# A change to a kernel

A Trainium2 kernel in raw Bass. Each change is traced through the code before it is run; then its result is given, and at the end why.

## The inputs

From the reference program:

~~~python
D_MODEL = 1024
BATCH = 1
SEQ = 512
DEPTH = 2
CHUNK = 64
HEAD_DIM = 64
ROPE_THETA = 10000.0
RMS_EPS = 1e-6
A_Q_HEADS = 8
A_KV_HEADS = 2
A_WINDOW = 128
A_WINDOW_CHUNKS = A_WINDOW // CHUNK
B_HEADS = 4
B_LEFT_CHUNKS = 8
REL_CLIP = 128
C_HEADS = 4
C_BLOCK = 128
D_FF = 2816
CONV_WIDTH = 3
A_Q = A_Q_HEADS * HEAD_DIM
A_KV = A_KV_HEADS * HEAD_DIM
B_HD = B_HEADS * HEAD_DIM
C_HD = C_HEADS * HEAD_DIM
IN_SPLITS = [A_Q, A_KV, A_KV, B_HD, B_HD, B_HD, C_HD, C_HD, C_HD, C_HEADS]
N_IN = sum(IN_SPLITS)
N_BRANCH = 3
kernel_name = "hybrid_gated_swa_chunkrel_fox_convglu"
_drawn_inputs = setup_inputs
def setup_inputs(seed: int = 0) -> dict:
    key = jax.random.key(seed)
    ks = jax.random.split(key, 20)
    f32 = jnp.float32
    def nrm(k, shape, scale):
        return jax.random.normal(k, shape, f32) * scale
    L = DEPTH
    return {
        "x": nrm(ks[0], (BATCH, SEQ, D_MODEL), 1.0),
        "norm1_g": 1.0 + nrm(ks[1], (L, D_MODEL), 0.02),
        "w_in": nrm(ks[2], (L, D_MODEL, N_IN), D_MODEL ** -0.5),
        "b_f": 3.0 + nrm(ks[3], (L, C_HEADS), 0.5),
        "sinks": nrm(ks[4], (L, A_Q_HEADS), 0.5),
        "rel_bias": nrm(ks[5], (L, B_HEADS, 2 * REL_CLIP + 1), 0.1),
        "w_gate": nrm(ks[6], (L, D_MODEL, N_BRANCH * D_MODEL), D_MODEL ** -0.5),
        "b_gate": nrm(ks[7], (L, N_BRANCH * D_MODEL), 0.02),
        "w_br_a": nrm(ks[8], (L, A_Q, D_MODEL), A_Q ** -0.5),
        "w_br_b": nrm(ks[9], (L, B_HD, D_MODEL), B_HD ** -0.5),
        "w_br_c": nrm(ks[10], (L, C_HD, D_MODEL), C_HD ** -0.5),
        "w_out": nrm(ks[11], (L, D_MODEL, D_MODEL), D_MODEL ** -0.5),
        "norm2_g": 1.0 + nrm(ks[12], (L, D_MODEL), 0.02),
        "w_up": nrm(ks[13], (L, D_MODEL, 2 * D_FF), D_MODEL ** -0.5),
        "conv_w": nrm(ks[14], (L, CONV_WIDTH, 2 * D_FF), CONV_WIDTH ** -0.5),
        "conv_b": nrm(ks[15], (L, 2 * D_FF), 0.02),
        "w_down": nrm(ks[16], (L, D_FF, D_MODEL), D_FF ** -0.5),
        "final_g": 1.0 + nrm(ks[17], (D_MODEL,), 0.02),
    }
def setup_inputs(seed=0):
    import zlib
    import numpy as np
    out = dict(_drawn_inputs(seed))
    spreads = {}
    factors = {'norm1_g': 5.404,
     'sinks': 8.0,
     'rel_bias': 6.722,
     'b_gate': 8.0,
     'norm2_g': 2.786,
     'final_g': 2.873}
    for name, (base, spread) in spreads.items():
        noise = np.random.default_rng([zlib.crc32(name.encode()), seed]).standard_normal(out[name].shape)
        drawn = base * np.exp(spread * noise) if base else spread * noise
        out[name] = __import__('jax').numpy.asarray(drawn.astype(out[name].dtype))
    for name, factor in factors.items():
        out[name] = (out[name] * factor).astype(out[name].dtype)
    return out
~~~

## The kernel

This version passes the check below. Parts that the changes do not touch are left out, as marked.

~~~python
from contextlib import ExitStack
import concourse.bass as bass
import numpy as np
from concourse import mybir
F32 = mybir.dt.float32
F32R = mybir.dt.float32r
ACT = mybir.ActivationFunctionType
ALU = mybir.AluOpType
P = 128
L = 2
S = 512
D = 1024
C = D // P
T = S // P
HD = 64
Q_SCALE = HD ** -0.5
EPS = 1e-6
A_PAIRS, B_PAIRS, C_PAIRS = 4, 2, 2
PAIRS = A_PAIRS + B_PAIRS + C_PAIRS
REL_CLIP = 128
D_FF = 2816
FF = D_FF // P
# ... lines 23 to 28 stand in the diff
LOWEST = -3e38
WARM = 19
RAW = 4
SPL = 2
SLOT = 8 * P
WIN = [("win", i) for i in range(10)] + [("vg", j) for j in range(C // 2)] + [("win", i) for i in range(10, 14)]
GATES = [u for b in range(3) for p in range(C // 2)
         for u in (("gate", b, 2 * p), ("gate", b, 2 * p + 1), ("proj", b, p))]
WOUT = [("wout", m) for m in range(C)]
MIX = WIN + GATES + WOUT
# ... lines 39 to 44 left out
Q_WIN = {0: 0, 1: 1, 2: 2, 3: 3, 6: 4, 7: 5, 10: 6, 11: 7}
# ... lines 46 to 59 left out
STEPS = A_STEPS + [(p, t, s) for p in range(A_PAIRS, PAIRS) for t in range(T) for s in range(2)]
# ... lines 61 to 77 left out
def groups_of_mixer():
    ahead, inside, g = {}, {}, 0
    for u, unit in enumerate(MIX):
# ... lines 81 to 90 left out
        n = {"proj": 2, "vg": T}.get(unit[0], 1)
        inside[u] = list(range(g, g + n))
        g += n
    return ahead, inside, g
AHEAD, INSIDE, GMIX = groups_of_mixer()
NBANK = 4
assert GMIX % NBANK == 0 and NMIX % SPL == 0 and NUP % RAW == 0 and NDOWN % RAW == 0
Q_A11, Q_S2, Q_A12, Q_A22 = range(4)
H2 = S // 2
LAST_W = {"p1": 0, "p5": S, "p6": 2 * S, "p4": 3 * S, "p2": 0, "p3": S, "p7": 2 * S}
LAST_X = {"p1": 0, "p6": H2, "p5": 2 * H2, "p4": 3 * H2, "p2": 0, "p7": H2, "p3": 2 * H2}
SPLITS_1 = ("w01", "x01", "x2", "w23", "x3")
# ... lines 103 to 109 stand in the diff
    before = min(q, KP) * len(SPLITS_1) + max(0, q - KP) * len(SPLITS_2)
    return before + splits_of(q).index(what) + 1
def order_of(q):
    return SECOND_PASS if q >= KP else FIRST_ENDS if q == KP - 1 else FIRST_PASS
def product_at(q, x):
    before = min(q, KP) * len(FIRST_PASS) + max(0, q - KP) * len(SECOND_PASS)
    return before + order_of(q).index(x) + 1
FOLDS = [(x, t) for x in ("u", "v") for t in range(2)]
LATE_FOLDS = [("v22", t) for t in range(2)]
END_FOLDS = [(x, t) for t in range(2) for x in ("c21", "c22")]
FOLD_AT = {x: i + 1 for i, x in enumerate(FOLDS + LATE_FOLDS + END_FOLDS)}
COPIES = [(x, t) for x in ("w", "u", "v", "c21") for t in range(2)]
# ... lines 122 to 127 stand in the diff
    parts = {}
    parts["ident"] = np.eye(P)
    parts["mean"] = np.full((P, P), 1.0 / D)
    parts["mask_b"] = np.where(j[:, :P] // chunk <= i // chunk, 0.0, NEG)
    parts["mask_c"] = np.concatenate([np.zeros((P, S - P)), np.where(j[:, :P] <= i, 0.0, NEG)], 1)
    frow = np.zeros((P, 5))
    for f in range(4):
        for part in range(2):
            frow[F_ROW[f] + 2 + part, f] = -1.0
            frow[F_ROW[f] + part, 4] = 1.0
# ... lines 138 to 174 left out
def build(nc, A):
    with ExitStack() as ctx:
# ... lines 177 to 195 left out
        v = sb("v", [P, 5, T, P])
# ... lines 197 to 227 left out
        stat = sb("stat", [P, 2, T])
        rt_col = sb("rt_col", [P, T])
# ... lines 230 to 236 left out
        x_in = q[:, :, :].rearrange("p c s -> p (c s)").rearrange("p (t d) -> p t d", t=T)
        out_st = x_in
# ... lines 239 to 241 left out
        y_sum = [[prob[t][:, :] for t in range(T)], [rel[:, t, :] for t in range(T)]]
        y_left = [y_sum[0][t] for t in range(T)]
        y_right = [y_sum[1][t] for t in range(T)]
        y_gained = [out_st[:, t, 0:S] for t in range(T)]
        gain_row, junk = tab[:, :, :].rearrange("p i s -> p (i s)"), tmp[0][:, :]
# ... lines 247 to 295 left out
        bank_of = {"p1": bank_s, "p5": [bank_t, bank_y], "p6": bank[0:2], "p4": bank[2:4],
                   "p2": bank_s, "p3": [bank_t, bank_y], "p7": bank[0:2]}
        for t in range(2):
            y_left[t] = bank_of["p2"][t][:, :]
# ... lines 300 to 348 left out
        v_mm = signal("v_mm", T - 1)
# ... lines 350 to 393 left out
        last_l = sem("last_l")
        last_p = sem("last_p")
        tile_a = sem("tile_a")
        copied = sem("copied")
        fold = sem("fold")
# ... lines 399 to 406 left out
        fin_yg = sem("fin_yg")
        fin_yp = sem("fin_yp")
        fin_root = sem("fin_root")
        fin_rec = sem("fin_rec")
        gain_row_in = sem("gain_row_in")
        o_fin_v = sem("o_fin_v")
        o_fin_a = sem("o_fin_a")
        o_fin_p = sem("o_fin_p")
        stored = sem("stored")
        past_wait = {e: sem(f"past_wait_{e}") for e in ("sp", "dve", "pool", "act")}
# ... lines 417 to 421 left out
        def cpar(l, chunk, what):
            return conv[:, dsl(l * (2 * FF * 4) + chunk * 4 + what, 1)]
# ... lines 424 to 430 left out
        for n_, u_ in enumerate(MIX):
            for kind_, c_, g_ in AHEAD[n_]:
                freed[g_] = (v_done, c_) if kind_ == "v" else freed[g_ - NBANK]
            for i_, g_ in enumerate(INSIDE[n_]):
# ... lines 435 to 445 left out
        def last_to(q_, what, part):
            ops = (x_ops if what[0] == "x" else w_ops)[slot_of(q_)][part]
            n = H2 if what[0] == "x" else S
            first, after = {"01": (0, 2), "23": (2, 4), "2": (2, 3), "3": (3, 4)}[what[1:]]
            return ops[:, first * n:after * n]
        def last_from(q_, what):
            if what[0] == "w":
                at = {"w01": 0, "w23": 2 * S, "w2": 2 * S}[what]
                return raw_last[q_ % 3][:, at:at + (S if what == "w2" else 2 * S)]
            if q_ < KP:
                return {"x01": x_quarter(q_, Q_A11, 2), "x2": s1_of(q_), "x3": x_quarter(q_, Q_A22)}[what]
            return x_quarter(q_ - KP, *(Q_A12, 2) if what == "x01" else (Q_A11,))
# ... lines 458 to 469 left out
        def _(sp):
            sp.dma_start(first[:, :], A["first"]).then_inc(half_in, 16)
            def load_x(c):
                sp.dma_start(h[:, c, :], A["x"][:, c, :]).then_inc(x_in_s[c], 16)
            load_x(1)
            load_x(3)
            sp.dma_start(raw[:, 0, SLOT // 2:SLOT], A["w_in"][0, 0, :, SLOT // 2:SLOT]).then_inc(raw_in[0], 16)
            for c in range(4, C):
                load_x(c)
            def weights(l, n):
                u = MIX[n]
                if u[0] == "win":
                    return A["w_in"][l, u[1]]
                if u[0] == "vg":
                    return A["w_v"][l, u[1]]
                if u[0] == "gate":
                    return A["w_gate"][l, u[1] * C + u[2]]
                if u[0] == "proj":
                    return A[("w_br_a", "w_br_b", "w_br_c")[u[1]]][l, u[2]]
                return A["w_out"][l, u[1]]
            def load_second():
                for i in range(2):
                    cols = slice(i * (SLOT // 2), (i + 1) * (SLOT // 2))
                    sp.dma_start(raw[:, 1, cols], A["w_in"][0, 1, :, cols]).then_inc(raw_in[1] if i else second_in, 16)
# ... lines 494 to 497 left out
            def load_next_first(l):
                sp.wait_ge(w_lo.sem, w_lo.at(l, UNITS - RAW))
                sp.dma_start(raw[:, 0, :], A["w_in"][l + 1, 0]).then_inc(raw_in[0], 16)
            def load_up(l, f, s, chunk):
                back = RAW if not isinstance(f, int) or f >= 2 else 2
                wait_alone(sp, "sp", w_lo.sem, w_lo.at(l, NMIX + f - back))
                sp.dma_start(raw[:, s, :], A["w_up"][l, dsl(chunk, 1)].rearrange("u p n -> p (u n)")).then_inc(raw_in[s], 16)
# ... lines 505 to 508 left out
            def load_down(l, half):
                cols = HALVES[half] // 2 * P
                for u, m, part in down_order(half):
# ... lines 512 to 514 left out
                    sp.dma_start(raw[:, s, 0:cols], A[f"w_down{half}"][l, 2 * m + part]).then_inc(raw_in[s], 16)
            def load_layer_head(l):
                sp.wait_ge(scores.sem, scores.at(l, -1))
                sp.dma_start(tab[:, :, :], A["rotary"]).then_inc(tab_in, 16)
                sp.wait_ge(wf_s.sem, wf_s.at(l, -1))
                sp.dma_start(wf[:, :, :], A["w_f"][l]).then_inc(wf_in, 16)
                sp.wait_ge(gate_t.sem, gate_t.at(l, -1))
                sp.dma_start(small[:, :], A["small"][l]).then_inc(small_in, 16)
# ... lines 523 to 532 left out
            def load_rel(l):
                sp.wait_ge(s_neg.sem, s_neg.at(l, -1))
                sp.dma_start(rel[:, :, :], A["rel"][l]).then_inc(relrow_in, 16)
            def load_down_last(l):
                for q_ in range(2 * KP):
# ... lines 538 to 541 left out
                    else:
                        sp.wait_ge(last_l, split_at(q_ - 3, "w23" if q_ - 3 < KP else "w01"))
                    to = raw_last[q_ % 3]
                    p = q_ % KP
                    if q_ < KP:
                        sp.dma_start(to[:, 0:S], A["w_last1"][p, :, 0:S]).then_inc(last_in[q_ % 3], 16)
                        sp.wait_ge(staged_out, 16 * p + 16)
                        sp.dma_start(to[:, S:4 * S], A["w_sums"][p, :, 0:3 * S]).then_inc(last_in[q_ % 3], 16)
                    else:
                        sp.dma_start(to[:, 2 * S:3 * S], A["w_sums"][p, :, 3 * S:4 * S]).then_inc(last_in[q_ % 3], 16)
                        sp.dma_start(to[:, 0:2 * S], A["w_last2"][p]).then_inc(last_in[q_ % 3], 16)
                    if q_ == KP:
                        sp.dma_start(gain_row, A["gain_row"]).then_inc(gain_row_in, 16)
            for l in range(L):
                for n in range(NMIX):
# ... lines 557 to 560 left out
                    if l == 0 and n == 2:
                        sp.dma_start(consts[:, :], A["consts"]).then_inc(const_in, 16)
# ... lines 563 to 568 left out
                    if (l, n) == (L - 1, STAGE_UNIT - 4):
                        sp.wait_ge(scores.sem, scores.at(l, NSTEP - 1))
                        sp.dma_start(staged[0][:, 0:4 * S], A["w_last1"][0]).then_inc(staged_in, 16)
                for half in range(1 if l == L - 1 else 2):
                    for j in range(2):
                        load_up_pair(l, half, j, j)
                    with sp.Fori(1, KP if l == L - 1 else HALVES[half] // 2) as it:
                        for jj in range(2):
                            load_up_pair(l, half, it * 2 + jj, jj)
                    if l == L - 1:
                        load_down_last(l)
                    else:
# ... lines 581 to 591 stand in the diff
            mm = nc.tensor.matmul
            pe.sem_inc(used.sem, used.head)
            pe.sem_inc(turned.sem, turned.head)
            pe.sem_inc(pv.sem, pv.head)
            pe.sem_inc(scores.sem, scores.head)
            pe.sem_inc(v_turn.sem, v_turn.head)
            def split_mm(out, col, s, xhi, xlo, start, stop, m=P):
                a, b = whi[:, s, col:col + m], wlo[:, s, col:col + m]
                mm(out, a, xhi, start=start, stop=False)
                mm(out, a, xlo, start=False, stop=False)
# ... lines 602 to 685 left out
            def pair_pv(l, p):
# ... lines 687 to 689 left out
                pe.wait_ge(v_done.sem, v_done.at(l, T))
                for t in range(T):
# ... lines 692 to 710 left out
            def turn_v(l, c, out):
                pe.wait_ge(qkv.sem, qkv.at(l, [i for i in V_WIN if V_WIN[i] == c][0]))
                for t in range(T):
                    last = nc.tensor.transpose(out[:, t * P:(t + 1) * P], vt[:, t * P:(t + 1) * P], ident[:, :])
                return last
            def ahead(l, n):
                if n == F_AT[l]:
# ... lines 718 to 720 left out
                    for c in range(C):
                        for t in range(T):
# ... lines 723 to 736 left out
            def mixer_tiles(u):
                if u[0] == "vg":
                    return [(t, c * S, hg[:, 0, 2 * u[1] + c, t * P:(t + 1) * P], hg[:, 1, 2 * u[1] + c, t * P:(t + 1) * P],
                             u[1] == 0 and c == 0, u[1] == C // 2 - 1 and c == 1) for t in range(T) for c in range(2)]
# ... lines 741 to 748 left out
            def mixer_unit(l, n):
# ... lines 750 to 759 left out
                for i, (gi, col, xhi, xlo, start, stop) in enumerate(tiles):
# ... lines 761 to 799 left out
            def up_pair(l, half, j, jj, first):
                f = UP0[half] + 2 * j
                for i in range(2):
                    pe.wait_ge(w_lo.sem, w_lo.at(l, NMIX + f + i))
                    lead = first and half == 0
                    if not isinstance(j, int) or j >= 2:
                        before = (hp, 2 * (PAIR0[half] + j) + i - NBANK)
                    else:
                        before = (h_mid if half else h_new, C - NBANK + 2 * j + i)
                    up_unit(l, i, before, 2 * jj + i, first=lead and i == 0)
# ... lines 810 to 841 left out
            def down_last(l):
# ... lines 843 to 845 left out
                turn_residual(bank_of["p5"], 4, 0)
                for q_ in range(2 * KP - 2):
                    for x in order_of(q_):
                        pe.wait_ge(last_l, split_at(q_, NEEDS[x]))
                        if q_ == 0 and x in ("p6", "p4"):
                            pe.wait_ge(hp.sem, hp.at(l, NUP - 3 if x == "p6" else NUP - 1))
                        if q_ == 0 and x == "p4":
                            pe.wait_ge(fin_diff, 3)
                            turn_residual(bank_of["p4"], 0, 2)
                        for t in range(2):
                            if q_ == KP and x == "p3":
                                pe.wait_ge(fold, FOLD_AT[("v", t)])
                            elif q_ == KP:
                                pe.wait_ge(copied, COPY_AT[("u" if x == "p7" else "w", t)])
                            last = tile(q_, x, t, (q_, x) == (0, "p6"), q_ == KP - 1)
                            if q_ == KP - 1 and t == 0:
                                last.then_inc(tile_a, 1)
                        last.then_inc(last_p, 1)
                ends = (2 * KP - 2, 2 * KP - 1)
                for x in SECOND_PASS:
                    for t in range(2):
                        for q_ in ends:
                            pe.wait_ge(last_l, split_at(q_, NEEDS[x]))
# ... lines 869 to 894 left out
        def _(act):
# ... lines 896 to 898 left out
            def split_hi(l, n, s, r, arrived, cols):
                act.wait_ge(raw_in[r], arrived)
                act.wait_ge(used.sem, used.at(l, n - SPL))
                fn(whi[:, s, 0:cols], raw[:, r, 0:cols], ACT.Copy).then_inc(w_hi.sem, 1)
# ... lines 903 to 906 left out
            def gained_hi(m, row, ready):
                act.wait_ge(h_new.sem, ready)
                fn(hg[:, 0, m, :], h[:, m, :], ACT.Copy, scale=gain(row, m)).then_inc(hg_hi.sem, 1)
# ... lines 910 to 922 left out
            def sum_hi(l, e):
                act.wait_ge(ssum_done.sem, ssum_done.at(l, e * C - 1))
                fn(ssum_r[:, 0, :], ssum[:, :], ACT.Copy).then_inc(ssum_hi.sem, 1)
# ... lines 926 to 928 left out
            def load_x(c):
                act.dma_start(h[:, c, :], A["x"][:, c, :]).then_inc(x_in_s[c], 16)
# ... lines 931 to 934 left out
            def first_hi(c):
                act.wait_ge(x_in_s[c], 16)
                fn(hg[:, 0, c, :], h[:, c, :], ACT.Copy, scale=gain(0, c)).then_inc(hg_hi.sem, 1)
# ... lines 938 to 943 left out
            fn(whi[:, 0, 0:SLOT // 2], first[:, 0:SLOT // 2], ACT.Copy).then_inc(half_hi, 1)
            for c in range(C):
                first_hi(c)
                if c == 3:
                    act.wait_ge(raw_in[0], 16)
                    fn(whi[:, 0, SLOT // 2:SLOT], raw[:, 0, SLOT // 2:SLOT], ACT.Copy).then_inc(w_hi.sem, 1)
            act.dma_start(conv[:, :], A["conv"]).then_inc(late_in, 16)
# ... lines 951 to 954 left out
            def forget_exp(l):
                act.wait_ge(f_abs.sem, f_abs.at(l, 0))
                fn(f_aux[0:4, :], f_aux[0:4, :], ACT.Exp, scale=-1.0).then_inc(f_exp.sem, 1)
# ... lines 958 to 960 left out
            def forget_hi(l):
                act.wait_ge(f_sum.sem, f_sum.at(l, 0))
                fn(f_part[0], f_cum[0:4, :], ACT.Copy).then_inc(f_hi.sem, 1)
            def split_qk_hi(l, item):
# ... lines 965 to 968 left out
                if kind == "qa":
                    fn(qa_rows(c, 0), q[:, c, :].rearrange("p (c n) -> p c n", n=CHUNK), ACT.Copy).then_inc(qk_hi.sem, 1)
                elif kind == "ka":
                    fn(ka_st[:, s, 0, :], k[:, 0, :], ACT.Copy, scale=own_half[:, s:s + 1]).then_inc(qk_hi.sem, 1)
                elif kind == "q":
                    if c >= A_PAIRS + B_PAIRS:
                        fn(fq[r, 2 * (c - A_PAIRS - B_PAIRS) + s, :], q[r, c, :], ACT.Copy)
                    fn(q_st[c][r, s, :], q[r, c, :], ACT.Copy).then_inc(qk_hi.sem, 1)
                else:
                    fn(k_st(c, s)[to * HD:(to + 1) * HD, 0, :], k[r, c, :], ACT.Copy).then_inc(qk_hi.sem, 1)
# ... lines 979 to 996 left out
            def step_copy(l, i):
                w, at = width(i), turned_at(i)
                act.wait_ge(turned.sem, turned.at(l, i))
                if i < NA:
                    if i % 4 == 0:
                        act.wait_ge(pv.sem, pv.at(l, max(-1, i // 4 - 2)))
                    fn(probT[:, :, at:at + P], pair(bank_t[:, 0:w]), ACT.Copy).then_inc(p_t.sem, 1)
# ... lines 1004 to 1006 left out
                fn(probT[:, i % 2, at:at + w], bank_t[:, 0:w], ACT.Copy).then_inc(p_t.sem, 1)
            def branch_hi(l, p):
                act.wait_ge(pv.sem, pv.at(l, p))
                if p < A_PAIRS:
                    fn(branch_a(p, 0), pair(bank_y[:, :]), ACT.Copy).then_inc(y_hi.sem, 1)
                    return
                fn(act2[:, p, 0, :], bank_y[:, :], ACT.Copy).then_inc(y_hi.sem, 1)
# ... lines 1014 to 1022 left out
            def rotate(l, n):
# ... lines 1024 to 1027 left out
                scale = Q_SCALE if n in Q_WIN else 1.0
                for r in range(4):
                    src, sign = (r + 1, -scale) if r % 2 == 0 else (r - 1, scale)
                    last = fn(rot[n % 2][32 * r:32 * r + 32, :], bank[g % 4][32 * src:32 * src + 32, :], ACT.Copy, scale=sign)
                last.then_inc(rotated.sem, 1)
            def merged_hi(l, m):
                act.wait_ge(summed.sem, summed.at(l, 2 * C + m))
                fn(act2[:, MERGED_AT[m], 0, :], acc[m], ACT.Copy, scale=0.5).then_inc(m_hi.sem, 1)
            def after(l, n):
# ... lines 1037 to 1039 left out
                if u[0] == "gate":
# ... lines 1041 to 1045 left out
                    fn(t[:, :], t[:, :], ACT.Tanh, scale=0.5, bias=gate_b[:, e:e + 1]).then_inc(gate_t.sem, 1)
# ... lines 1047 to 1052 left out
            def conv_tap2(l, i, jj, pair):
# ... lines 1054 to 1058 left out
                fn(cv[i][jj], hpad[i][jj][:, 2:HP], ACT.Identity, scale=cpar(l, i * FF + pair, 2),
                   bias=cpar(l, i * FF + pair, 3)).then_inc(tap2.sem, 1)
            def up_pair(l, half, j, jj, before, store=None):
# ... lines 1062 to 1064 left out
                if before:
# ... lines 1066 to 1068 left out
                if before or half == 1:
                    split_hi_ffn(l, f + 1, 2 * jj + 1, SLOT)
                if before:
                    gated(l, half, j - 1, 1 - jj)
            def gated(l, half, j, jj):
                pair = PAIR0[half] + j
                conv_tap2(l, 1, jj, pair)
                act.wait_ge(tap0.sem, tap0.at(l, 2 * pair))
                fn(th[jj], cv[0][jj], ACT.Silu).then_inc(silu.sem, 1)
                if l == L - 1:
                    return
                act.wait_ge(glu.sem, glu.at(l, pair))
                fn(act2[:, dsl(j, 1), 0, :].rearrange("p c s -> p (c s)"), th[jj], ACT.Copy).then_inc(glu_hi.sem, 1)
            def residual_in():
                act.wait_ge(fin_tr, 1)
                for t in range(2):
                    fn(y_sum[1][2 + t], bank_s[t][:, :], ACT.Copy).then_inc(fin_res, 1)
# ... lines 1086 to 1096 stand in the diff
                    act.wait_ge(used.sem, used.at(l, NMIX + NUP - 1))
                if what[0] == "w":
                    act.wait_ge(last_in[q_ % 3], 32 * (q_ // 3 + 1))
                elif first and what != "x3":
                    act.wait_ge(pair_sum, 2 * q_ + 2)
                elif first:
                    act.wait_ge(glu.sem, glu.at(l, 2 * q_ + 1))
                elif what == "x01":
                    act.wait_ge(x_sums, q_ - KP + 1)
                if (q_, what) == (0, "x01"):
                    act.wait_ge(staged_out, 16 * KP)
                fn(last_to(q_, what, 0), last_from(q_, what), ACT.Copy).then_inc(last_h, 1)
            def load_staged(p):
                wait_alone(act, "act", staged_out, 16 * p)
                act.dma_start(staged[1][:, 0:4 * S], A["w_last1"][dsl(p, 1)].rearrange("u p n -> p (u n)")).then_inc(staged_in, 16)
            def store_staged(p, to):
                wait_alone(act, "act", w_sums, 4 * p + 4)
                act.dma_start(A["w_sums"][dsl(p, 1)].rearrange("u p n -> p (u n)"), to[:, S:5 * S]).then_inc(staged_out, 16)
            def copy_out(x):
                to, source = {"w": (w_sum, "p1"), "u": (u_sum, "p6"), "v": (v_sum, "p5"), "c21": (y_sum[0][2:4], "p4")}[x]
                for t in range(2):
                    if x == "u":
                        act.wait_ge(fold, FOLD_AT[("u", t)])
                    elif t == 0:
                        act.wait_ge(tile_a, 1 + FIRST_ENDS.index(source))
                    else:
                        act.wait_ge(last_p, product_at(KP - 1, source))
                    fn(to[t], bank_of[source][t][:, :], ACT.Copy).then_inc(copied, 1)
            def down_last(l, last):
                for q_ in range(2 * KP):
                    for what in splits_of(q_):
                        last_hi(l, q_, what)
                        if (q_, what) == (KP, "x01"):
# ... lines 1130 to 1132 left out
                    if q_ == 2:
                        gated(l, 0, last, 1)
                        fn(stat[:, 1, 0:1], eps, ACT.Sqrt)
                    if q_ == KP:
                        for x in ("u", "v", "c21"):
                            copy_out(x)
            for l in range(L):
                for n in range(NMIX):
                    if n + 1 == NMIX:
                        split_hi_ffn(l, 0, 0, SLOT)
                    elif (l, n) == (0, 0):
                        act.wait_ge(second_in, 16)
                        fn(whi[:, 1, 0:SLOT // 2], raw[:, 1, 0:SLOT // 2], ACT.Copy).then_inc(second_hi, 1)
                        act.wait_ge(raw_in[1], 16)
                        fn(whi[:, 1, SLOT // 2:SLOT], raw[:, 1, SLOT // 2:SLOT], ACT.Copy).then_inc(w_hi.sem, 1)
                    elif l > 0 or n not in (1, 2):
                        split_hi_mixer(l, n + 1)
                    if l == 0 and n == 0:
# ... lines 1151 to 1155 left out
                        fn(stat[:, 1, 0:1], eps, ACT.Sqrt)
# ... lines 1157 to 1181 left out
                split_hi_ffn(l, 1, 1, SLOT)
                after(l, NMIX - 1)
                act.wait_ge(late_in, 16)
                for half in range(1 if l == L - 1 else 2):
                    last = FF - 1 if l == L - 1 else HALVES[half] - 1
                    if half == 0:
                        fn(stat[:, 1, 0:1], eps, ACT.Sqrt)
                        sum_hi(l, 1)
                    up_pair(l, half, 0, 0, False)
                    if half == 0:
# ... lines 1192 to 1201 stand in the diff
                            up_pair(l, half, it * 2, 0, True)
                            up_pair(l, half, it * 2 + 1, 1, True, it)
                        down_last(l, last)
                        continue
                    with act.Fori(1, HALVES[half] // 2) as it:
                        for jj in range(2):
                            up_pair(l, half, it * 2 + jj, jj, True)
                    cols = HALVES[half] // 2 * P
                    done = [None, None]
                    for u, m, part in down_order(half):
# ... lines 1212 to 1225 left out
            def square_left(i, t):
                if i > 0:
                    act.wait_ge(fin_left, i)
                if t > 1:
                    act.wait_ge(fold, FOLD_AT[("c21", t - 2)])
                else:
                    act.wait_ge(tile_b, TILE_AT[("p2", t)])
                fn(junk, y_left[t], ACT.Square, accum_out=mx[:, t:t + 1]).then_inc(fin_left, 1)
            def square_right(i, t):
                if t > 1:
                    act.wait_ge(fold, FOLD_AT[("c22", t - 2)])
# ... lines 1237 to 1241 left out
            def root_of(i, t):
                act.wait_ge(fin_bias, i + 1)
                act.wait_ge(fin_sq, i + 1)
                fn(stat[:, 0, t:t + 1], nmx[:, t:t + 1], ACT.Sqrt, scale=1.0 / D,
                   bias=sums[:, t:t + 1]).then_inc(fin_root, 1)
            square_left(0, 2)
            square_right(0, 2)
            root_of(0, 2)
            square_left(1, 3)
            square_right(1, 3)
            root_of(1, 3)
            square_left(2, 0)
            square_left(3, 1)
            square_right(2, 0)
# ... lines 1256 to 1266 stand in the diff
            dve.sem_inc(w_lo.sem, w_lo.head)
            dve.sem_inc(s_max.sem, s_max.head)
            dve.sem_inc(s_neg.sem, s_neg.head)
            dve.sem_inc(s_exp.sem, s_exp.head)
            dve.sem_inc(y_lo.sem, y_lo.head)
            dve.sem_inc(wf_s.sem, wf_s.head)
            dve.sem_inc(glu_lo.sem, glu_lo.head)
            def split_lo(l, n, s, r, cols):
                dve.wait_ge(w_hi.sem, w_hi.at(l, n))
                ve.tensor_tensor(wlo[:, s, 0:cols], raw[:, r, 0:cols], whi[:, s, 0:cols].bitcast(F32),
# ... lines 1277 to 1283 left out
            for c in range(C):
                dve.wait_ge(x_in_s[c], 16)
                dve.wait_ge(hg_hi.sem, c + 1)
                ve.scalar_tensor_tensor(out=hg[:, 1, c, :], in0=h[:, c, :], scalar=gain(0, c), in1=hi_f[:, c, :],
                                        op0=ALU.mult, op1=ALU.subtract).then_inc(hg_lo.sem, 1)
# ... lines 1289 to 1296 left out
            def norm_lo(l, e, m, row):
                dve.wait_ge(hg_hi.sem, hg_hi.at(l, e))
                ve.scalar_tensor_tensor(out=hg[:, 1, m, :], in0=h[:, m, :], scalar=gain(row, m), in1=hi_f[:, m, :],
                                        op0=ALU.mult, op1=ALU.subtract).then_inc(hg_lo.sem, 1)
# ... lines 1301 to 1307 left out
            def scale_tables(l):
                dve.wait_ge(rt_done.sem, rt_done.at(l, 0))
                dve.wait_ge(tab_in, 16 * l + 16)
                for i in range(2):
                    ve.tensor_tensor(tab[:, i, :], tab[:, i, :], rt[:, :], ALU.mult).then_inc(tab_r.sem, 1)
                dve.wait_ge(tab_r.sem, tab_r.at(l, 1))
            def forget_x(l):
                dve.wait_ge(f_ps.sem, f_ps.at(l, 0))
                for t in range(T):
                    r, c = slice(32 * t, 32 * t + 4), slice(t * P, (t + 1) * P)
                    last = ve.tensor_tensor(f_lin[0:4, c], bank_t[r, 0:P], rt[r, c], ALU.mult)
# ... lines 1319 to 1328 left out
            def values_out(l, n, t):
                if t == 0:
                    dve.wait_ge(rt_cols, T * (l + 1))
                if t < T - 1:
# ... lines 1333 to 1335 left out
                ve.tensor_scalar(v[:, 1:5, t, :], bank[INSIDE[n][t] % 4][:, :].rearrange("p (k d) -> p k d", k=4),
                                 rt_col[:, t:t + 1], None, ALU.mult).then_inc(v_done.sem, 1)
            def columns_of_rt(l):
                for t in range(T):
                    ve.tensor_tensor_reduce(out=tmp[0][:, t * P:(t + 1) * P], in0=rt[:, t * P:(t + 1) * P], in1=ident, scale=1.0,
                                            scalar=0.0, op0=ALU.mult, op1=ALU.add, accum_out=rt_col[:, t:t + 1]).then_inc(rt_cols, 1)
# ... lines 1342 to 1348 left out
            def split_qk_lo(l, n, item):
# ... lines 1350 to 1355 left out
                elif kind == "ka":
                    ve.scalar_tensor_tensor(out=ka_st[:, s, 1, :], in0=k[:, 0, :], scalar=own_half[:, s:s + 1],
                                            in1=ka_st[:, s, 0, :].bitcast(F32),
                                            op0=ALU.mult, op1=ALU.subtract).then_inc(qk_lo.sem, 1)
# ... lines 1360 to 1370 left out
            def step_max_a(l, i):
                g, c = STEPS[i]
                r, w = 2 * (i % 4), P if c > 0 else CHUNK
                if i == 0:
                    dve.wait_ge(small_in, 16 * l + 16)
                    ve.tensor_scalar(nsink[:, :], small[:, 3 * C:3 * C + 4], -1.0, None, ALU.mult).then_inc(sink_n.sem, 1)
# ... lines 1377 to 1389 left out
            def step_max(l, i):
# ... lines 1391 to 1402 left out
                ve.tensor_tensor_reduce(out=prob[i % NPROB][:, 0:w], in0=bank_s[i % 2][:, 0:w], in1=bias, scale=1.0,
# ... lines 1404 to 1406 left out
                ve.tensor_scalar(nmx[:, r:r + 1], mx[:, r:r + 1], -1.0, None, ALU.mult).then_inc(s_neg.sem, 1)
            def step_norm_a(l, i):
# ... lines 1409 to 1415 left out
                ve.tensor_tensor(both, both, rsum[:, r:r + 2].unsqueeze(2).to_broadcast([P, 2, P]),
                                 ALU.mult).then_inc(s_norm.sem, 1)
            def step_norm(l, i):
# ... lines 1419 to 1425 left out
                ve.tensor_scalar(prob[i % NPROB][:, 0:w], prob[i % NPROB][:, 0:w], rsum[:, r:r + 1], None,
                                 ALU.mult).then_inc(s_norm.sem, 1)
# ... lines 1428 to 1445 left out
            def ahead(l, n):
# ... lines 1447 to 1456 left out
                if n == AUG_AT and l == 0:
                    for f in range(4):
                        r = slice((1 - f % 2) * HD, (2 - f % 2) * HD)
                        ve.tensor_scalar(fq[r, f, :], rt[r, :], 0.0, frow[r, f:f + 1], ALU.mult, ALU.add)
                    ve.tensor_scalar(fk[:, :], rt[:, :], 0.0, frow[:, 4:5], ALU.mult, ALU.add).then_inc(f_blank, 1)
            def after(l, n):
# ... lines 1463 to 1468 left out
                if u[0] == "vg":
                    if u[1] == C // 2 - 1:
                        for t in range(N_STEPS[n], T):
                            values_out(l, n, t)
                elif u[0] == "win":
                    i = u[1]
                    if i in ROPE:
                        scale = Q_SCALE if i in Q_WIN else 1.0
                        dst = q[:, Q_WIN[i], :] if i in Q_WIN else k[:, K_WIN[i], :]
                        dve.wait_ge(rotated.sem, rotated.at(l, i))
                        ve.scalar_tensor_tensor(out=dst, in0=b[:, :], scalar=scale, in1=tab[:, 0, :],
                                                op0=ALU.mult, op1=ALU.mult).then_inc(rope_cos.sem, 1)
                        turned_half = rot[i % 2][:, :]
                        ve.tensor_tensor(turned_half, turned_half, tab[:, 1, :], ALU.mult).then_inc(rope_sin.sem, 1)
# ... lines 1483 to 1485 left out
                    elif i in Q_WIN:
                        ve.scalar_tensor_tensor(out=q[:, Q_WIN[i], :], in0=b[:, :], scalar=Q_SCALE, in1=rt[:, :],
                                                op0=ALU.mult, op1=ALU.mult).then_inc(qkv.sem, 1)
                    elif i in K_WIN:
                        ve.tensor_tensor(k[:, K_WIN[i], :], b[:, :], rt[:, :], ALU.mult).then_inc(qkv.sem, 1)
                    else:
                        dve.wait_ge(v_turn.sem, v_turn.at(l, V_WIN[i] - 1))
                        ve.tensor_tensor(vt[:, :], b[:, :], rt[:, :], ALU.mult).then_inc(qkv.sem, 1)
                elif u[0] == "gate":
                    ve.tensor_tensor(tmp[u[2] % 2][:, :], b[:, :], rt[:, :], ALU.mult).then_inc(gate_x.sem, 1)
                elif u[0] == "proj":
                    for i in range(2):
# ... lines 1498 to 1506 left out
                        if u[1] == 0:
                            ve.scalar_tensor_tensor(out=acc[m], in0=t[:, :], scalar=1.0, in1=bi[:, :],
                                                    op0=ALU.add, op1=ALU.mult).then_inc(summed.sem, 1)
                        else:
                            ve.scalar_tensor_tensor(out=t[:, :], in0=t[:, :], scalar=1.0, in1=bi[:, :],
                                                    op0=ALU.add, op1=ALU.mult).then_inc(prod.sem, 1)
                            dve.wait_ge(prod.sem, prod.at(l, e - C))
                            ve.tensor_tensor(acc[m], acc[m], t[:, :], ALU.add).then_inc(summed.sem, 1)
                    if u[1] == 2:
                        for m in (2 * u[2], 2 * u[2] + 1):
                            dve.wait_ge(m_hi.sem, m_hi.at(l, m))
                            ve.scalar_tensor_tensor(out=act2[:, MERGED_AT[m], 1, :], in0=acc[m], scalar=0.5,
                                                    in1=act2[:, MERGED_AT[m], 0, :].bitcast(F32),
                                                    op0=ALU.mult, op1=ALU.subtract).then_inc(m_lo.sem, 1)
# ... lines 1521 to 1526 left out
            def hp_evac(l, half, i, j, jj):
                dve.wait_ge(used.sem, used.at(l, NMIX + UP0[half] + 2 * j + i))
                ve.tensor_tensor(hpad[i][jj][:, 2:HP], bank[2 * jj + i][:, :], rt[:, :], ALU.mult).then_inc(hp.sem, 1)
            def taps(l, half, i, j, jj):
# ... lines 1531 to 1533 left out
                ve.scalar_tensor_tensor(out=cv[i][jj], in0=hpad[i][jj][:, 1:HP - 1], scalar=cpar(l, i * FF + pair, 1),
                                        in1=cv[i][jj], op0=ALU.mult, op1=ALU.add).then_inc(tap1.sem, 1)
                dve.wait_ge(tap1.sem, tap1.at(l, e))
                ve.scalar_tensor_tensor(out=cv[i][jj], in0=hpad[i][jj][:, 0:S], scalar=cpar(l, i * FF + pair, 0),
                                        in1=cv[i][jj], op0=ALU.mult, op1=ALU.add).then_inc(tap0.sem, 1)
            def gated(l, half, j, jj):
# ... lines 1540 to 1544 left out
                ve.tensor_tensor(to, th[jj], cv[1][jj], ALU.mult).then_inc(glu.sem, 1)
# ... lines 1546 to 1556 left out
            def up_pair(l, half, j, jj, before, before2):
# ... lines 1558 to 1562 left out
                elif before and not before2 and half == 0:
# ... lines 1564 to 1566 left out
                if before:
# ... lines 1568 to 1571 left out
                if not before and half == 0:
# ... lines 1573 to 1575 left out
                if before:
                    gated(l, half, j - 1, 1 - jj)
                if before or half == 1:
# ... lines 1579 to 1582 left out
            def last_lo(q_, what):
                dve.wait_ge(last_h, split_at(q_, what))
                ve.tensor_tensor(last_to(q_, what, 1), last_from(q_, what), last_to(q_, what, 0).bitcast(F32),
                                 ALU.subtract).then_inc(last_l, 1)
# ... lines 1587 to 1603 left out
            def second_activations(p):
                dve.wait_ge(last_l, split_at(p, "x3"))
# ... lines 1606 to 1618 left out
            def fold_in(x, t):
                if x == "u":
                    if t == 0:
                        dve.wait_ge(tile_a, 1 + FIRST_ENDS.index("p6"))
                    else:
                        dve.wait_ge(last_p, product_at(KP - 1, "p6"))
                    dve.wait_ge(copied, COPY_AT[("w", t)])
                    to, what = bank_of["p6"][t][:, :], w_sum[t]
                elif x == "v":
                    dve.wait_ge(copied, COPY_AT[("v", t)])
                    to, what = bank_of["p5"][t][:, :], u_sum[t]
                elif x == "v22":
                    to, what = y_sum[1][2 + t], v_sum[t]
                elif x == "c22":
                    dve.wait_ge(fold, FOLD_AT[("v22", t)])
                    to, what = y_sum[1][2 + t], bank_of["p7"][t][:, :]
                else:
                    dve.wait_ge(tile_b, TILE_AT[("p7", t)])
                    to, what = y_sum[0][2 + t], bank_of["p7"][t][:, :]
                ve.tensor_tensor(to, to, what, ALU.add).then_inc(fold, 1)
            def down_last(l, last):
                for q_ in range(2 * KP):
                    for what in splits_of(q_):
# ... lines 1642 to 1647 stand in the diff
                        taps(l, 0, 0, last, 1)
                    if q_ == 2:
                        gated(l, 0, last, 1)
# ... lines 1651 to 1658 stand in the diff
            def halve_gate_bias(l):
                dve.wait_ge(small_in, 16 * l + 16)
                ve.tensor_scalar(gate_b[:, :], small[:, 0:3 * C], 0.5, None, ALU.mult).then_inc(half_b.sem, 1)
            for l in range(L):
                for n in range(NMIX):
                    if n + 1 == NMIX:
                        split_lo_ffn(l, 0, 0, SLOT)
                    elif (l, n) == (0, 0):
                        dve.wait_ge(second_hi, 1)
                        ve.tensor_tensor(wlo[:, 1, 0:SLOT // 2], raw[:, 1, 0:SLOT // 2],
# ... lines 1669 to 1681 left out
                    if n == 1 - l:
                        dve.wait_ge(wf_in, 16 * l + 16)
                        row = gains[:, 2 * l * C:2 * l * C + C]
                        ve.tensor_tensor(wf_g[:, :, :], wf[:, :, :], row.unsqueeze(2).to_broadcast([P, C, 4]),
                                         ALU.mult).then_inc(wf_s.sem, 1)
# ... lines 1687 to 1720 left out
                    if n == QK_UNIT:
                        for i, item in enumerate(SPLIT_QK[0]):
# ... lines 1723 to 1765 left out
                            gated_lo(l, half, last, 1)
                        if done is not None:
                            down_evac(l, half, u - 1, done)
                        done = m if part == 1 else None
                    if half == 1:
                        if l + 1 < L:
                            split_lo_mixer(l + 1, 0)
                        down_evac(l, half, 2 * C - 1, C - 1)
                        norm_lo(l, 2 * C - 1, C - 1, 2 * l + 2)
# ... lines 1775 to 1783 stand in the diff
            def gain_left(i, t):
                dve.wait_ge(fin_left, i + 1)
                ve.tensor_tensor(y_gained[t], y_left[t], gain_row[:, 0:S], ALU.mult).then_inc(fin_yg, 1)
            dve.wait_ge(gain_row_in, 16)
            fold_in("c21", 0)
            fold_in("c22", 0)
# ... lines 1790 to 1803 stand in the diff
            def add_square(m, ready, own):
                if m == 0:
                    wait_alone(pool, "pool", sq_done.sem, ready)
                    nc.gpsimd.tensor_copy(ssum[:, :], sq[0][:, :]).then_inc(ssum_done.sem, 1)
                else:
                    pool.wait_ge(sq_done.sem, ready)
                    pool.wait_ge(ssum_done.sem, own)
                    nc.gpsimd.tensor_tensor(ssum[:, :], ssum[:, :], sq[m % 2][:, :], ALU.add).then_inc(ssum_done.sem, 1)
            zeros = k[:, 4, 0:2 * P]
            nc.gpsimd.memset(zeros, 0.0).then_inc(wf_zero, 1)
            pool.wait_ge(wf_zero, 1)
            nc.gpsimd.tensor_copy(blank[:, :], zeros).then_inc(wf_zero, 1)
            for l in range(L):
                for e in range(2):
                    if (l, e) == (L - 1, 1):
                        continue
# ... lines 1820 to 1832 stand in the diff
def kernel(**inputs):
    import concourse.bacc as bacc
    from concourse.bass_utils import run_bass_kernel_spmd
    a = {name: np.ascontiguousarray(x) for name, x in inputs.items()}
    def chunks(x):
        x = x.reshape(*x.shape[:-1], -1, P)
        return np.moveaxis(x, -1, 0)
    norms = np.stack([a["norm1_g"], a["norm2_g"]], 1).reshape(2 * L, D)
    small = np.zeros((L, P, 3 * C + 9), np.float32)
    small[:, :, 0:3 * C] = np.moveaxis(chunks(a["b_gate"]), 0, 1)
# ... lines 1843 to 1864 left out
    arrays = {
# ... lines 1866 to 1871 left out
        "gain_row": np.broadcast_to(a["final_g"], (P, D)),
# ... lines 1873 to 1886 left out
~~~

## The check

Each version is built for the chip and then run in the instruction-level simulator with its race detector on. The run must end, and the outputs must be finite and agree with the reference within bounds. A version can fail by a data race, a semaphore race, a deadlock, NaN or inf, wrong values, a read of memory that it has not written, or a refusal by the build. The simulator fills memory that was never written with NaN and refuses most reads of bytes that still belong to an earlier tile.

## Change 1, to the kernel above

~~~diff
--- before.py
+++ after.py
@@ -23,6 +23,7 @@
 HALVES = (12, 10)
 KP = FF // 2
 STAGE_UNIT = 55
+RING = KP + 5
 FIRST_PASS, SECOND_PASS = ("p1", "p5", "p6", "p4"), ("p7", "p2", "p3")
 FIRST_ENDS = ("p1", "p6", "p5", "p4")
 NEG = -1e30
@@ -103,7 +104,7 @@
 SPLITS_2 = ("w2", "x01", "w01", "x2")
 NEEDS = {"p1": "x01", "p5": "x2", "p6": "w23", "p4": "x3", "p7": "x01", "p2": "w01", "p3": "x2"}
 def slot_of(q):
-    return 2 if q == 2 * KP - 1 else q % 2
+    return q % 2 if q < RING else (q - RING + 2) % 3
 def splits_of(q):
     return SPLITS_1 if q < KP else SPLITS_2
 def split_at(q, what):
@@ -122,6 +123,7 @@
 COPY_AT = {x: i + 1 for i, x in enumerate(COPIES)}
 TILE_AT = {(x, t): 2 * i + t + 1 for i, x in enumerate(("p7", "p2", "p3")) for t in range(2)}
 LAST_ORDER = (2, 3, 0, 1)
+OUT_ORDER = ((2, 1, 1), (2, 0, 1), (3, 1, 2), (0, 1, 3), (3, 0, 2), (1, 1, 4))
 def const_array():
     i, j = np.arange(P)[:, None], np.arange(2 * P)[None, :]
     chunk = S // 8
@@ -581,11 +583,10 @@
                         load_down(l, half)
                 if l + 1 < L:
                     load_next_first(l)
-            for i, t in enumerate(LAST_ORDER):
-                for half in range(1 if i == T - 1 else 0, 2):
-                    sp.wait_ge(o_fin_v if half else o_fin_p, i + 1)
-                    sp.dma_start(A["out"][0, t * P:(t + 1) * P, half * S:(half + 1) * S],
-                                 out_st[:, t, half * S:(half + 1) * S]).then_inc(stored, 16)
+            for t, half, count in OUT_ORDER:
+                sp.wait_ge(o_fin_v if half else o_fin_p, count)
+                sp.dma_start(A["out"][0, t * P:(t + 1) * P, half * S:(half + 1) * S],
+                             out_st[:, t, half * S:(half + 1) * S]).then_inc(stored, 16)
             sp.wait_ge(stored, 2 * T * 16)
         @block.tensor
         def _(pe):
@@ -1086,11 +1087,12 @@
             def last_hi(l, q_, what):
                 first = q_ < KP
                 s, r = q_ % 2, raw_last[q_ % 3]
-                if q_ == 2 * KP - 1:
-                    act.wait_ge(last_l, split_at(KP + 4, "x2"))
+                if q_ == RING:
+                    act.wait_ge(last_l, split_at(RING - 1, "x2"))
                 elif q_ >= 2:
-                    x = {"w01": "p5", "x01": "p6", "x2": "p5", "w23": "p4", "x3": "p4"}[what] if q_ < KP else order_of(q_ - 2)[-1]
-                    act.wait_ge(last_p, product_at(q_ - 2, x))
+                    before = q_ - 2 if q_ < RING else q_ - 3
+                    x = {"w01": "p5", "x01": "p6", "x2": "p5", "w23": "p4", "x3": "p4"}[what] if q_ < KP else order_of(before)[-1]
+                    act.wait_ge(last_p, product_at(before, x))
                 elif what[0] == "w":
                     act.wait_ge(used.sem, used.at(l, NMIX + NUP - (2 if (q_, what) == (0, "w01") else 1)))
                 elif q_ == 1:
@@ -1192,10 +1194,10 @@
                         root(l, 1)
                     up_pair(l, half, 1, 1, True)
                     if l == L - 1:
-                        residual_in()
                         act.wait_ge(ssum_done.sem, ssum_done.at(l, C - 1))
                         load_staged(1)
                         up_pair(l, half, 2, 0, True)
+                        residual_in()
                         up_pair(l, half, 3, 1, True, 1)
                         with act.Fori(2, KP) as it:
                             load_staged(it)
@@ -1256,11 +1258,12 @@
             root_of(2, 0)
             square_right(3, 1)
             root_of(3, 1)
-            act.wait_ge(fin_rec, T)
             act.wait_ge(fin_yg, 2)
-            fn(out_st[:, 1, 0:S], y_gained[1], ACT.Copy, scale=stat[:, 1, 1:2]).then_inc(o_fin_a, 1)
-            act.wait_ge(o_fin_a, 1)
-            act.dma_start(A["out"][0, P:2 * P, 0:S], out_st[:, 1, 0:S]).then_inc(stored, 16)
+            for i, t in enumerate((1, 0)):
+                act.wait_ge(fin_rec, T)
+                fn(out_st[:, t, 0:S], y_gained[t], ACT.Copy, scale=stat[:, 1, t:t + 1]).then_inc(o_fin_a, 1)
+                act.wait_ge(o_fin_a, i + 1)
+                act.dma_start(A["out"][0, t * P:(t + 1) * P, 0:S], out_st[:, t, 0:S]).then_inc(stored, 16)
         @block.vector
         def _(dve):
             ve = nc.vector
@@ -1642,6 +1645,9 @@
                         last_lo(q_, what)
                         if (q_, what) == (0, "x2"):
                             hp_evac(l, 0, 1, last, 1)
+                        if (q_, what) == (KP, "x01"):
+                            fold_in("u", 0)
+                            fold_in("u", 1)
                     if q_ < KP:
                         second_activations(q_)
                     if q_ == 1:
@@ -1651,8 +1657,8 @@
                     if q_ == 3:
                         activation_sums(l, KP - 1)
                     if q_ == KP:
-                        for x, t in FOLDS:
-                            fold_in(x, t)
+                        fold_in("v", 0)
+                        fold_in("v", 1)
                     if q_ == KP + 3:
                         for x, t in LATE_FOLDS:
                             fold_in(x, t)
@@ -1775,9 +1781,10 @@
             def bias_of(i, t):
                 dve.wait_ge(fin_left, i + 1)
                 ve.tensor_scalar(sums[:, t:t + 1], mx[:, t:t + 1], 1.0 / D, eps, ALU.mult, ALU.add).then_inc(fin_bias, 1)
-            def final_out(i, t):
+            def reciprocal_of(i, t):
                 dve.wait_ge(fin_root, i + 1)
                 ve.reciprocal(stat[:, 1, t:t + 1], stat[:, 0, t:t + 1]).then_inc(fin_rec, 1)
+            def final_out(i, t):
                 dve.wait_ge(fin_rec, i + 1)
                 ve.scalar_tensor_tensor(out=out_st[:, t, S:2 * S], in0=y_right[t], scalar=stat[:, 1, t:t + 1],
                                         in1=gain_row[:, S:2 * S], op0=ALU.mult, op1=ALU.mult).then_inc(o_fin_v, 1)
@@ -1790,14 +1797,18 @@
             bias_of(0, 2)
             fold_in("c21", 1)
             fold_in("c22", 1)
+            reciprocal_of(0, 2)
             final_out(0, 2)
             bias_of(1, 3)
             gain_left(2, 0)
             bias_of(2, 0)
+            reciprocal_of(1, 3)
+            bias_of(3, 1)
+            gain_left(3, 1)
             final_out(1, 3)
-            gain_left(3, 1)
-            bias_of(3, 1)
+            reciprocal_of(2, 0)
             final_out(2, 0)
+            reciprocal_of(3, 1)
             final_out(3, 1)
         @block.gpsimd
         def _(pool):
@@ -1820,13 +1831,10 @@
                     for m in range(C):
                         add_square(m, sq_done.at(l, e * C + m), ssum_done.at(l, e * C + m - 1))
             pool.wait_ge(gain_row_in, 16)
-            for i, t in enumerate(LAST_ORDER[0:3]):
-                if t > 1:
-                    pool.wait_ge(fold, FOLD_AT[("c21", t - 2)])
-                    nc.gpsimd.tensor_tensor(y_gained[t], y_left[t], gain_row[:, 0:S], ALU.mult).then_inc(fin_yp, 1)
-                    pool.wait_ge(fin_yp, i + 1)
-                else:
-                    pool.wait_ge(fin_yg, 1)
+            for i, t in enumerate(LAST_ORDER[0:2]):
+                pool.wait_ge(fold, FOLD_AT[("c21", t - 2)])
+                nc.gpsimd.tensor_tensor(y_gained[t], y_left[t], gain_row[:, 0:S], ALU.mult).then_inc(fin_yp, 1)
+                pool.wait_ge(fin_yp, i + 1)
                 pool.wait_ge(fin_rec, i + 1)
                 nc.gpsimd.tensor_scalar(out_st[:, t, 0:S], y_gained[t], stat[:, 1, t:t + 1], None,
                                         ALU.mult).then_inc(o_fin_p, 1)
~~~

### Trace

1. Hunks in order.
   - `RING = KP + 5`.
   - `slot_of` becomes a rotation of three from q = RING (operands `w_ops`, `x_ops`).
   - `OUT_ORDER` is new.
   - The SP store loop uses it (`o_fin_v`, `o_fin_p`, `stored`).
   - `last_hi` waits on new predecessors (`last_l`, `last_p`).
   - ACT `residual_in` moves behind `up_pair(l, half, 2, 0, True)` (`bank_s`, `rel`, `fin_res`).
   - ACT scales and stores two left halves (`out_st`, `o_fin_a`).
   - DVE folds "u" earlier, and "v" stays.
   - `final_out` is split into `reciprocal_of` and `final_out`, and the tail is reordered.
   - Pool loses its third trip.

2. Slots, with KP = 11 and RING = 16. For q = 0..15 the slot is q % 2, so 14 has 0 and 15 has 1. From q = 16 on, `(q - RING + 2) % 3` gives 16:2, 17:0, 18:1, 19:2, 20:0, 21:1. Is each slot's former holder the one waited for? `before = q_ - 3` gives 17→14 (slot 0), 18→15 (1), 19→16 (2), 20→17 (0), 21→18 (1). All match. For q = 13..15 it is q − 2, also matching. The wait is on `product_at(before, "p3")`, the last product of that q. The Trainium skill's TensorE page says matmuls start and complete in program order, so p7 and p2 of that q are covered too.

3. Does PE ever fail to reach those counts? The largest `before` is 18. PE's plain loop runs q = 0..19, and only 20 and 21 are taken together in the `ends` loop. `product_at(18, "p3")` = 44 + 21 + 3 = 68, reached inside the plain loop. PE at q = 18 needs splits of 18 only, which need product 15. No circle.

4. First use of slot 2, at q = 16. The old code wrote slot 2 at q = 21 behind `split_at(KP + 4, "x2")`; the new wait is `split_at(RING - 1, "x2")`, the same q = 15. Suspicion: did the old code lean on stronger ordering? Yes in effect: ACT at q = 20 had already waited for products of 18, so the explicit wait was weaker than what held. Slot 2's memory is therefore safe now only if everything overlaid on it is finished after split 15. That count suits a layout over the activation quarters of p = 0..4, since split 15 is the last reader of `x_quarter(4, Q_A11)`. The folds of "u", "v" and `LATE_FOLDS` (q = 14) precede DVE's split of 15. The definition of slot 2 is in lines left out; no printed line contradicts the wait.

5. Raw ring. SP loads `raw_last[q_ % 3]` behind `last_l` of q − 3, unchanged. ACT still waits `last_in` at 32*(q//3+1). ACT running one q further ahead reads only landed bytes. DVE's low part waits `last_h` for the same split, so it inherits ACT's wait for the slot.

6. Early fold of "u". DVE after `last_lo(11, "x01")` runs `fold_in("u", 0)`: `tile_a` >= 2 and `copied` >= 1; then t = 1: `last_p` >= `product_at(10, "p6")` = 42 and `copied` >= 2. The "w" copies must come from ACT before its own wait for fold "u". The loop at q = KP copies only u, v, c21, and `COPY_AT` puts w first, so w is in the lines left out after `last_hi(11, "x01")`. ACT gets there without needing DVE's later splits of 11: its "x01" wait is product (9, p4) and `x_sums` >= 1. PE's q = 10 needs splits of 10, already behind DVE. No circle.

7. Do banks collide in that fold? "u" reads and writes `bank[0]`, `bank[1]`. PE at q = 10 goes on to p5 (`bank_t`, `bank_y`) and p4 (`bank[2:4]`); ACT copies `bank_s`. PE's next write to `bank[0:2]` is p7 of q = 11, behind `copied` for u, itself behind the fold. While t = 0 folds, PE may write `bank[1]`, a different bank. The PSUM page's rule is per bank and quadrant, so this is clear. Fold order u0, u1, v0, v1 keeps `FOLD_AT` at 1..4; fold v waits `copied` for v, after ACT's u copies.

8. `residual_in`. It waits `fin_tr` >= 1, reads `bank_s[t]`, writes `y_sum[1][2 + t]` (part of `rel`), and raises `fin_res` twice. Could some engine need `fin_res` before ACT's `up_pair` 2 can end? The printed parts show `bank_s` next written by p1 in `down_last`, far later, and the up units use `bank`. The waiters of `fin_res` are in lines left out, so a circle is not shown. `load_staged(1)` waits only `staged_out` >= 16 and does not read the residual.

9. DVE tail against ACT tail.
   - Order on DVE: rec 0, final 0, bias 1, gain 0 (`gain_left(2, 0)`), bias 2, rec 1, bias 3, gain 1, final 1, rec 2, final 2, rec 3, final 3.
   - ACT's root 1 needs `fin_bias` 2, given before DVE's wait `fin_left` >= 3 in `gain_left(2, 0)`.
   - ACT then runs left 2 and left 3 with no DVE wait after root 1, so `fin_left` reaches 4 and bias 3 and gain 1 proceed.
   - Rec 1 needs `fin_root` 2, already possible. Root 2 needs `fin_bias` 3, and root 3 needs 4, both earlier on DVE. No circle.

10. Reads in that tail. `final_out` waits `fin_rec` >= i + 1, and reciprocals run in the order 1, 2, 3, 4; final 1 after rec 1, final 2 after rec 2. The wait covers DVE's own write of `stat`, as the VectorE page demands for a same-engine read. `gain_left(3, 1)` reads `bank_s[1]` after `fin_left` 4, so ACT's square of it is done. `final_out(2, 0)` reads `y_right[0]` after root 2, behind `fin_sq` 3, so ACT's square of that bank is over.

11. ACT's last part. `fin_yg` >= 2 covers both gains, into `y_gained[0]` and `[1]`. `fin_rec` >= 4 covers both scales. Each copy is in place on `out_st[:, t, 0:S]`, then `o_fin_a` 1 and 2 gate the DMAs. Pool's third trip is gone, so no second writer of t = 0.

12. Stores. `OUT_ORDER` counts: v-halves 2:1, 3:2, 0:3, 1:4 follow DVE's final order; p-halves 2:1, 3:2 follow Pool's two trips. Six from SP plus two from ACT cover all eight halves, and `stored` reaches 8*16 = 128 = 2*T*16, the value of one full wait. `fin_yp` on Pool reaches 1 and 2, both waited in place.

13. Weighing: no fault is established. The riskiest new access is the write to slot 2 at q = 16, five steps sooner, closed by `act.wait_ge(last_l, split_at(RING - 1, "x2"))` as far as printed. The moved `residual_in` rests on unseen `fin_res` waiters. The forecast is that the version passes, with a race on slot 2 the main residue of doubt.

Verdict before the run: it passes the check (chance of passing: 75 in 100).

### Result

The version passed the check. It also gave the right result on a Trainium2 chip.

## Why change 1 passed

A near version deadlocked:

~~~text
DeadlockException: Deadlock detected!
simulate(): machine quiescent with 36 timeline(s) still parked — deadlock:
  core 0 I-12552: parked on SemWait { wait: SyncWait { sync_type: semaphore, id: 208, ant_name: Some("copied"), wait_mode: sem_ge_imm, wait_value: Some(5), wait_reg: None }, receive_overhead_ns: 7 }
  core 0 I-12753: parked on SemWait { wait: SyncWait { sync_type: semaphore, id: 209, ant_name: Some("fold"), wait_mode: sem_ge_imm, wait_value: Some(7), wait_reg: None }, receive_overhead_ns: 35 }
[cut]
~~~

From that version to this one:

~~~diff
--- before.py
+++ after.py
@@ -1646,4 +1646,7 @@
                         if (q_, what) == (0, "x2"):
                             hp_evac(l, 0, 1, last, 1)
+                        if (q_, what) == (KP, "x01"):
+                            fold_in("u", 0)
+                            fold_in("u", 1)
                     if q_ < KP:
                         second_activations(q_)
@@ -1654,7 +1657,4 @@
                     if q_ == 3:
                         activation_sums(l, KP - 1)
-                        if (q_, what) == (KP, "x01"):
-                            fold_in("u", 0)
-                            fold_in("u", 1)
                     if q_ == KP:
                         fold_in("v", 0)
~~~

The easiest place to break is DVE's fold chain at q = KP = 11. ACT's `copy_out("u")` first waits `fold` at `FOLD_AT[("u", t)]`, that is 1 and 2. DVE's `fold_in("v", 0)` waits `copied` at `COPY_AT[("v", 0)]`, which is 5 after two copies each of w and u. So both u folds must be issued on DVE before the first v fold. The hunk that puts `if (q_, what) == (KP, "x01"):` inside the loop over `splits_of(q_)` does that, and the next hunk leaves only the v folds under `if q_ == KP:`.

In the near version that test stood under `if q_ == 3:`. There `q_` is 3, never 11, so the body emitted nothing and no u fold existed. `copied` could pass no further than the w copies, 2. The parked wait `copied` >= 5 is `fold_in("v", 0)` on DVE. `fold` >= 7 is `FOLD_AT[("c21", 0)]`, likely Pool's wait, since ACT would stop earlier at `fold` >= 1. The message is cut and names no engine.

The rule comes from the code: a semaphore reaches a value only if the instruction that raises it is emitted, and ahead of its engine's own dependent wait.

The trace in hindsight. The forecast was right. Steps 6 and 7 decided it. Step 6 recounts: `product_at(KP - 1, "p6")` is 42, and the u folds wait `copied` 1 and 2. Step 7 keeps `FOLD_AT` at u0, u1, v0, v1 = 1 to 4. The trace did not say that losing the u folds would hang ACT and DVE.

Step 4 rested on the unprinted layout of slot 2, step 6 on the unprinted w copies, step 8 on unprinted waiters of `fin_res`, and step 10 on an unprinted assignment of `y_right[0]` to a bank. The passing run reported no race and no deadlock, which settles those doubts for the checker; the chip gave the right result in its run.

To carry over. When a semaphore's increments move within a Python loop that emits instructions, check that the guard can be true where it stands, and that they precede the same engine's wait that depends on them.
